# A change to a kernel

A Trainium2 kernel in raw Bass. Each change is traced through the code before it is run; then its result is given, and at the end why.

## The inputs

From the reference program:

~~~python
D_MODEL = 1024
BATCH = 1
SEQ = 512
DEPTH = 1
CTX_LEN = 256
GRID_W = 64
ROPE_BASE = 10000.0
NORM_EPS = 1e-6
DA_HEADS = 4
DA_QK_DIM = 64
DA_V_DIM = 2 * DA_QK_DIM
DA_WIDTH = DA_HEADS * DA_V_DIM
Q_BLOCK = 128
GLA_HEADS = 4
GLA_K_DIM = 64
GLA_V_DIM = 128
GLA_WIDTH = GLA_HEADS * GLA_V_DIM
GLA_GATE_RANK = 16
GLA_GATE_TAU = 16.0
GLA_CHUNK = 64
MIX_WIDTH = DA_WIDTH + GLA_WIDTH
IN_PROJ_SIZES = (DA_HEADS * 2 * DA_QK_DIM, DA_HEADS * 2 * DA_QK_DIM, DA_WIDTH,
                 GLA_HEADS * GLA_K_DIM, GLA_HEADS * GLA_K_DIM, GLA_WIDTH, GLA_WIDTH,
                 GLA_GATE_RANK, GLA_GATE_RANK)
IN_PROJ_DIM = sum(IN_PROJ_SIZES)
N_GROUPS = 4
EXPERTS_PER_GROUP = 8
N_EXPERTS = N_GROUPS * EXPERTS_PER_GROUP
TOP_K = 2
EXPERT_HIDDEN = 512
DISPATCH_BLOCK = 128
DEPTH_2 = 2
N_BRANCHES = 3
NA_HEADS = 8
NA_HEAD_DIM = 64
NA_WIDTH = NA_HEADS * NA_HEAD_DIM
NA_WIN_H = 8
NA_WIN_W = 16
GM_GROUPS = 4
GM_CHUNK = 128
GM_GROUP_DIM = 128
MLA_HEADS = 8
MLA_Q_RANK = 256
def setup_inputs(seed=0):
    out = dict(first_inputs(seed))
    for name, value in second_inputs(seed + 1).items():
        if name != "x":
            out[name + "_2"] = value
    return out
def setup_inputs(seed=0):
    import zlib
    import numpy as np
    out = dict(_drawn_inputs(seed))
    spreads = {}
    factors = {'norm_mix_g': 7.044,
     'norm_ffn_g': 3.747,
     'da_lambda': 8.0,
     'da_subln_g': 8.0,
     'gla_gate_b': 5.829,
     'gla_norm_g': 8.0,
     'router_group_b': 8.0,
     'router_expert_b': 7.042,
     'final_norm_g': 2.71,
     'ctx_2': 3.259,
     'g_norm1_2': 8.0,
     'g_norm2_2': 4.594,
     'na_q_gain_2': 8.0,
     'na_k_gain_2': 8.0,
     'na_rpb_2': 34.104,
     'gm_ln_g_2': 8.0,
     'gm_ln_b_2': 8.0,
     'gm_b_s_2': 8.0,
     'mla_cq_gain_2': 8.0,
     'mla_ckv_gain_2': 8.0,
     'mla_q_gain_2': 8.0,
     'mla_k_gain_2': 8.0}
    for name, (base, spread) in spreads.items():
        noise = np.random.default_rng([zlib.crc32(name.encode()), seed]).standard_normal(out[name].shape)
        drawn = base * np.exp(spread * noise) if base else spread * noise
        out[name] = jnp.asarray(drawn.astype(out[name].dtype))
    for name, factor in factors.items():
        out[name] = (out[name] * factor).astype(out[name].dtype)
    return out
~~~

## The kernel

This version passes the check below. Parts that the changes do not touch are left out, as marked.

~~~python
import math
from contextlib import ExitStack
import numpy as np
import concourse.bass as bass
from concourse import mybir
F32 = mybir.dt.float32
F32R = mybir.dt.float32r
I32 = mybir.dt.int32
U32 = mybir.dt.uint32
ALU = mybir.AluOpType
ACT = mybir.ActivationFunctionType
AX = mybir.AxisListType.X
P = 128
D = 1024
KT = D // P
TL, TC = 4, 2
TA = TL + TC
NTOK = TA * P
CHUNK = 64
EPS = 1e-6
# ... lines 21 to 24 left out
PW = IN1
# ... lines 26 to 29 left out
C_ID, C_TF, C_TB, C_BLK, C_US, C_CH = 0, 128, 256, 384, 512, 640
# ... lines 31 to 66 left out
class Plan:
    def __init__(self, n, owners):
        self.mm0, self.own, self.val = n["mm"], owners, []
        for o in owners:
            if o != "-":
                n[o] += 1
            self.val.append(n.get(o, 0))
        n["mm"] += len(owners)
    def done(self, i):
        return self.mm0 + i + 1
def program(nc, I, out):
    ctx = ExitStack()
    with ctx:
# ... lines 80 to 86 left out
        def sem(name):
            return ctx.enter_context(nc.semaphore(name))
        ring = sb("ring", [P, 2 * HALF])
        xl = sb("xl", [P, TA, D])
        hT = sb("hT", [P, KT * NTOK])
        pj = sb("pj", [P, TA * PW])
        cst = sb("consts", [P, C_N])
        small = sb("small", [P, 1296])
        Z = sb("Z", [P, 10700])
        ps = ctx.enter_context(nc.psum_tensor("ps", [P, 8 * BANK], F32))
        hT_hi, hT_lo = over("hT_hi", "hT", 0, 6144), over("hT_lo", "pj", 12288, 6144)
        h1_hi, h1_lo = over("h1_hi", "pj", 6144, 6144), over("h1_lo", "xl", 0, 6144)
        w_hi, w_lo = over("w_hi", "Z", 0, 4096), over("w_lo", "Z", 4096, 4096)
        hm_lo = over("hm_lo", "xl", 0, 6144)
# ... lines 101 to 103 left out
        pjt = pj[:, :].rearrange("p (t n) -> p t n", t=TA)
        def bank(b, n=BANK):
            return ps[:, b * BANK:b * BANK + n]
        def C(at, n=P):
            return cst[:, at:at + n]
        ident = C(C_ID)
        cols = small[:, 0:R_ALL]
        modc = small[:, 252:540].rearrange("p (l n) -> p l n", l=3)
        Ac = small[:, 540:636].rearrange("p (l w n k) -> p l w n k", l=3, w=2, n=2)
        st = small[:, 640:1240]
        xspill = nc.dram_tensor("xspill", (P, TA * D), F32, kind="Internal").ap()
        modp = nc.dram_tensor("modp", (3, 2, 6 * D), F32, kind="Internal").ap()
        modd = nc.dram_tensor("modd", (3, 2, 6 * D), F32, kind="Internal").ap()
        hTd = nc.dram_tensor("hTd", (P, KT * NTOK), F32, kind="Internal").ap()
        xnd = nc.dram_tensor("xnd", (TL * P, D), F32, kind="Internal").ap()
        rowtok = nc.dram_tensor("rowtok", (NBLK * CAP, 1), I32, kind="Internal").ap()
        ybuf = nc.dram_tensor("ybuf", (NBLK * CAP, D), F32, kind="Internal").ap()
        stage_done = sem("stage_done")
        mm_done, evac_a, evac_v = sem("mm_done"), sem("evac_a"), sem("evac_v")
        EV = {"a": evac_a, "v": evac_v}
        slot_in = [sem("slot0_in"), sem("slot1_in")]
        params_in, cols_in, mod_st = sem("params_in"), sem("cols_in"), sem("mod_st")
# ... lines 126 to 132 stand in the diff
        mring_in = [sem(f"merge_slot{i}_in") for i in range(4)]
        r_ok = sem("r_ok")
        modq_in, modq_T = sem("modq_in"), sem("modq_T")
        mod_done, mod_out, modT_done, modc_ok = sem("mod_done"), sem("mod_out"), sem("modT_done"), sem("modc_ok")
        modb_ok, modd_in, cols_done, cols_ok = sem("modb_ok"), sem("modd_in"), sem("cols_done"), sem("cols_ok")
        x_in = sem("x_in")
        silu_c = sem("silu_c")
        sumsq, var, std, xn_ok = sem("sumsq"), sem("var"), sem("std"), sem("xn_ok")
        s_done, s_free_v = sem("s_done"), sem("s_free_v")
        mx_ok, e_ok, a_ok, t_done = sem("mx_ok"), sem("e_ok"), sem("a_ok"), sem("t_done")
        et_a, et_v, o_done, y_ok = sem("et_a"), sem("et_v"), sem("o_done"), sem("y_ok")
        prep_done, prep_a, prep_v = sem("prep_done"), sem("prep_a"), sem("prep_v")
        v2a, a2v, v2p, prm = sem("v2a"), sem("a2v"), sem("v2p"), sem("prm")
        out_in, gate_in = sem("out_in"), sem("gate_in")
        rparams, zero_ok, rowz, idx_ok = sem("rparams"), sem("zero_ok"), sem("rowz"), sem("idx_ok")
        scat, rows_in, xg_in, xn_st = sem("scat"), sem("rows_in"), sem("xg_in"), sem("xn_st")
        w_used = [sem(f"w_used{m}") for m in range(3)]
        w_in_ = [sem(f"w_in{m}") for m in range(6)]
        xt_done, xt_a, xt_v, silu_ok = sem("xt_done"), sem("xt_a"), sem("xt_v"), sem("silu_ok")
        hu_ok, ht_done, ht_a = sem("hu_ok"), sem("ht_done"), sem("ht_a")
        y_a, y_v, y_out, yg_free = sem("y_a"), sem("y_v"), sem("y_out"), sem("yg_free")
        prm2, rp_ok, rp_in, tb_free, tb_ok = sem("prm2"), sem("rp_ok"), sem("rp_in"), sem("tb_free"), sem("tb_ok")
        tb_in = [sem("tb_in0"), sem("tb_in1")]
        spill, unspill = sem("spill"), sem("unspill")
        y_stored = sem("y_stored")
        ex_used, ybz = sem("ex_used"), sem("ybz")
        yg_in, fng_in = [sem("yg_in0"), sem("yg_in1")], sem("fng_in")
        def tally():
            return {k: 0 for k in ("mm", "a", "v", "fence", "chunk", "ss", "var", "std", "xn", "at", "a2v", "v2a", "v2p", "prm")}
        def fence(eng, n):
            eng.drain().then_inc(stage_done, 1)
            n["fence"] += 4
            eng.wait_ge(stage_done, n["fence"])
        def load_chunk(sp, n, dst, src, rel):
            c = n["chunk"]
            if rel[c % 2]:
                sp.wait_ge(mm_done, rel[c % 2])
            o = (c % 2) * HALF
            sp.dma_start(dst(ring[:, o:o + HALF]), src).then_inc(slot_in[c % 2], 16)
# ... lines 172 to 186 left out
        def mod_slot(c):
            if c < EARLY:
                return pj[:, HALF * c:HALF * c + HALF], mod_in[c], 16
# ... lines 190 to 230 left out
        def pe_mod_turn(pe, layers):
            for l in layers:
                pe.wait_ge(modr_in[l], 16)
                nc.tensor.transpose(bank(l, 96), modr[0:96, P * l:P * l + P], ident[0:96, 0:96]).then_inc(modT_done, 1)
            for l in layers:
                pe.wait_ge(modc_ok, l + 1)
                nc.tensor.transpose(bank(3 + l, P)[0:96, :], modc[:, l, :], ident).then_inc(modT_done, 1)
# ... lines 238 to 249 left out
        def act_mod_turn(act, layers):
            for i, l in enumerate(layers):
                act.wait_ge(modT_done, 2 * layers[0] + len(layers) + i + 1)
                act.activation(modr[0:96, P * l:P * l + P], bank(3 + l, P)[0:96, :], ACT.Copy).then_inc(modb_ok, 1)
# ... lines 254 to 256 left out
        def sp_first(sp):
            sp.dma_start(cst[:, :], I["cst"]).then_inc(params_in, 16)
            sp.dma_start(xl[:, 0:TL, :], I["x"][0].rearrange("(t p) d -> p t d", p=P)).then_inc(x_in, 16)
            sp.dma_start(xl[:, TL:TA, :], I["ctx"][0].rearrange("(t p) d -> p t d", p=P)).then_inc(x_in, 16)
            for c in range(EARLY):
                load_mod(sp, c)
        def pe_first(pe):
# ... lines 264 to 273 left out
            nc.tensor.transpose(bank(5, 32), modq, ident[0:32, 0:32]).then_inc(modq_T, 1)
        def act_first(act, n):
            act.wait_ge(cols_done, 1)
            act.activation(cols, bank(0, R_ALL), ACT.Copy).then_inc(cols_ok, 1)
# ... lines 278 to 282 left out
        def dve_first(dve, n):
            dve_stats(dve, n, TA)
            for t in range(TA):
                nc.vector.tensor_scalar(XE(t), xl[:, t, :], st[:, 32 + t:33 + t], None, ALU.mult).then_inc(xn_ok, 1)
# ... lines 287 to 317 left out
        junk = Z[:, 0:D]
        xn = [Z[:, D:2 * D], Z[:, 2 * D:3 * D]]
        def plan_norm(n, nt):
            return Plan(n, "av" * nt)
        def pe_norm(pe, n, nt, keep=None):
            p = plan_norm(n, nt)
            for t in range(nt):
                pe.wait_ge(xn_ok, n["xn"] + t + 1)
# ... lines 326 to 336 left out
        def act_stats(act, n, nt):
# ... lines 338 to 341 left out
            last.then_inc(sumsq, 1)
            n["var"] += 1
            act.wait_ge(var, n["var"])
            act.activation(st[:, 24:24 + nt], st[:, 8:8 + nt], ACT.Sqrt).then_inc(std, 1)
        def act_norm(act, n, nt, l, m, early=False):
# ... lines 347 to 350 left out
            for t in range(nt):
                i = 2 * t
                act.wait_ge(mm_done, p.done(i))
                for k in range(4):
                    last = act.activation(hTk[:, k, 128 * t:128 * t + 128], bank(i % 4)[:, 128 * k:128 * k + 128], ACT.Identity,
                                          scale=Ac[:, l, t // TL, m, k:k + 1],
                                          bias=modc[:, l, 48 * (t // TL) + 24 * m + k:48 * (t // TL) + 24 * m + k + 1])
                last.then_inc(evac_a, 1)
        def dve_stats(dve, n, nt):
            n["ss"] += 1
            dve.wait_ge(sumsq, n["ss"])
            nc.vector.tensor_scalar(st[:, 8:8 + nt], st[:, 16:16 + nt], 1.0 / D, EPS, ALU.mult, ALU.add).then_inc(var, 1)
# ... lines 363 to 366 left out
        def dve_norm(dve, n, nt, l, m, keep=None, early=False):
# ... lines 368 to 370 left out
            for t in range(nt + 1):
                if t < nt and not early:
                    if t >= 2 and keep is None:
                        dve.wait_ge(mm_done, p.done(2 * t - 3))
                    dst = xn[t % 2] if keep is None else keep(t)
                    nc.vector.tensor_scalar(dst, xl[:, t, :], st[:, 32 + t:33 + t], None, ALU.mult).then_inc(xn_ok, 1)
                if t >= 1:
# ... lines 378 to 380 left out
                    for k in range(4):
                        kk = 4 + k
# ... lines 383 to 477 left out
        def pe_attn(pe, n, heads, units):
# ... lines 479 to 506 left out
            def transp(i):
# ... lines 508 to 512 left out
                E = A.E(i, 0)
# ... lines 514 to 547 left out
        def prep_out(eng, A, j, who):
# ... lines 549 to 553 left out
            dst = (kT if side == "k" else qT)[h % 2][0:rows_, 128 * ts[0]:128 * ts[-1] + 128]
# ... lines 555 to 569 left out
        def act_attn(act, n, heads, units):
            A = Attn(n, heads, units)
            def exps(i):
                u = units[i]
                k0 = 128 * u["keys"][0]
                for m in range(A.nm):
# ... lines 576 to 579 left out
                    E = A.E(i, m)[:, k0:768]
                    src = E if u["bias"] is not None else ps[:, 1024 * (g % 2) + k0:1024 * (g % 2) + 768]
                    act.activation(E, src, ACT.Exp, bias=stat(i, m), scale=1.0 if u["bias"] is not None else u["scale"],
                                   accum_out=stat(i, 2 + m)).then_inc(e_ok, 1)
# ... lines 584 to 599 left out
        def dve_attn(dve, n, heads, units, lam=None, tables=None):
            A = Attn(n, heads, units)
            def maxima(i):
                u = units[i]
                k0 = 128 * u["keys"][0]
                for m in range(A.nm):
# ... lines 606 to 608 left out
                    if u["bias"] is not None:
                        if i >= A.depth:
                            dve.wait_ge(t_done, A.t[i - A.depth][1])
                        E = A.E(i, m)
# ... lines 613 to 618 left out
                    nc.vector.tensor_scalar(stat(i, m), stat(i, 6 + m), -1.0 if u["bias"] is not None else -u["scale"],
                                            None, ALU.mult).then_inc(mx_ok, 1)
# ... lines 621 to 663 left out
            def src(h):
                return lambda side, t: pjt[:, t, (DK if side == "k" else DQ) + 128 * h:(DK if side == "k" else DQ) + 128 * h + 128]
# ... lines 666 to 684 left out
        def rms_heads(eng, who, n, tiles, view, H, dh, gain, mul=1.0, at=0):
# ... lines 686 to 893 left out
        def each_states(eng, n, who):
            p = plan_st(n)
            for ci in range(12):
                if p.own[ci] == who:
                    eng.wait_ge(mm_done, p.done(ci))
                    dst = Z[:, 512 * ci:512 * ci + 512]
# ... lines 900 to 1075 left out
        def dve_route(dve, n):
# ... lines 1077 to 1102 left out
            V.tensor_tensor(g, g, bc(sc(0), NG), ALU.subtract).then_inc(v2a, 1)
# ... lines 1104 to 1122 left out
            V.tensor_tensor(sc(5), sc(4), sc(3), ALU.subtract).then_inc(v2a, 1)
# ... lines 1124 to 1134 left out
            dve.wait_ge(mm_done, p.done(2))
# ... lines 1136 to 1246 left out
        def act_moe(act):
            nit = trips(act)
            with act.Fori(0, nit) as i:
                act.wait_ge(xt_done, 2 * i + 3)
                for k in range(4):
                    last = act.activation(xgT[:, k, :], bank(0)[:, 128 * k:128 * k + 128], ACT.Identity,
                                          scale=fA[:, k:k + 1], bias=fsh[:, k:k + 1])
# ... lines 1254 to 1257 left out
                act.activation(hd, bank(4), ACT.Copy).then_inc(ht_a, 1)
                act.wait_ge(w_used[2], i + 2)
                act.wait_ge(y_out, 16 * i + 16)
                act.activation(yo[:, 0:512], bank(5), ACT.Copy).then_inc(y_a, 1)
# ... lines 1262 to 1288 left out
        def dve_comb(dve, n):
            n["gate"] += 32
            dve.wait_ge(gate_in, n["gate"])
            for t in range(TL):
# ... lines 1293 to 1300 left out
                nc.vector.tensor_tensor(xl[:, t, :], xl[:, t, :], y0, ALU.add).then_inc(yg_free, 1)
        def act_final(act, n):
            act.wait_ge(yg_free, TL)
            for t in range(TL):
                act.activation(junk, xl[:, t, :], ACT.Square, accum_out=st[:, t:t + 1])
                act.drain()
            act.activation(st[:, 16:20], st[:, 0:4], ACT.Copy).then_inc(sumsq, 1)
            n["var"] += 1
            act.wait_ge(var, n["var"])
            act.activation(st[:, 24:28], st[:, 8:12], ACT.Sqrt).then_inc(std, 1)
        def dve_final(dve, n):
            n["ss"] += 1
            dve.wait_ge(sumsq, n["ss"])
            nc.vector.tensor_scalar(st[:, 8:12], st[:, 16:20], 1.0 / D, EPS, ALU.mult, ALU.add).then_inc(var, 1)
            n["std"] += 1
            dve.wait_ge(std, n["std"])
            nc.vector.reciprocal(st[:, 32:36], st[:, 24:28])
            dve.drain()
            for t in range(TL):
                nc.vector.scalar_tensor_tensor(xl[:, t, :], xl[:, t, :], st[:, 32 + t:33 + t], fng, ALU.mult, ALU.mult)
        TQ = (ALLT, LAT)
# ... lines 1322 to 1325 left out
        wsr = Z[:, 10188:10700].rearrange("p (g q) -> p g q", g=4)
        wsT = Z[:, 8076:8588]
        rpt = Z[:, 7948:8076]
        tbt = [Z[:, 6144:7936], hT[:, 0:1792], hT[:, 1792:3584], Z[:, 6144:7936]]
        Qf = hT[:, 0:4608].rearrange("p (t n) -> p t n", t=TA)
        cqT = Z[:, 0:1536].rearrange("p (k n) -> p k n", k=2)
# ... lines 1332 to 1347 stand in the diff
                for half in range(2):
                    off = (l * 120 + (2 * q + h) * 15 + 1 - half) * 64 * P + 63
                    src = bass.AP(tensor=rpbd, offset=off, ap=[[P - 1, 64], [64 * P, 14], [1, 64]])
                    pool.dma_start(t4[64 * half:64 * half + 64, h], src).then_inc(tb_in[q % 2], 16)
        def make_table(pool, l, q, h):
# ... lines 1353 to 1355 left out
            pool.tensor_tensor(t3, t3, C(C_NM, 64).unsqueeze(1).broadcast_to([P, 14, 64]), ALU.mult)
            pool.drain()
            last = pool.tensor_tensor(t3, t3, C(C_NB, 64).unsqueeze(1).broadcast_to([P, 14, 64]), ALU.add)
# ... lines 1359 to 1362 left out
        class Proj:
            def __init__(self, n, l):
                self.fp, self.hu = n.get("fp", 0), n.get("hu", 0)
                self.plan = plan_lin(n, BL2[l])
                self.pieces, self.used, i, halves = [], [], 0, self.hu
                for j, (c0, c1, ts, _) in enumerate(BL2[l]):
                    for k0, k1 in ((0, 4), (4, 8)) if c1 - c0 > 256 else ((0, 8),):
                        self.pieces.append((j, k0, k1, i))
                        if k1 == KT:
                            self.used.append((mm_done, self.plan.done(i + len(ts) - 1)))
                        else:
                            halves += 1
# ... lines 1375 to 1384 stand in the diff
                             I["w_in_2"][l][P * k0:P * k1, c0:c1].rearrange("(k p) n -> p k n", p=P)).then_inc(proj_in[x % 2], 16)
            sp.wait_ge(*R.used[-1])
            sp.wait_ge(*R.used[-2])
            rel[0] = rel[1] = 0
        def proj_width(l, R, x):
            j, k0, k1, _ = R.pieces[x]
            return (k1 - k0) * (BL2[l][j][1] - BL2[l][j][0])
        def proj_round(act, n, l, R, x):
            if x >= len(R.pieces):
                return
            w = proj_width(l, R, x)
            act.wait_ge(proj_in[x % 2], 16 * (len(R.pieces) // 2 * l + x // 2 + 1))
            if x >= 2:
                act.wait_ge(*R.used[x - 2])
# ... lines 1399 to 1406 stand in the diff
                n["wr"] = n.get("wr", 0) + 1
                pool.wait_ge(wr_ok, n["wr"])
                pool.tensor_tensor(WP[x % 2][1][:, 0:w], raw[x % 2][:, 0:w], WP[x % 2][0][:, 0:w], ALU.subtract).then_inc(w_lo_ok, 1)
        def pe_proj(pe, n, l):
            R = Proj(n, l)
            for x, (j, k0, k1, g0) in enumerate(R.pieces):
# ... lines 1413 to 1415 left out
                for i, t in enumerate(ts, g0):
                    if k0 == 0 and i >= 8:
                        pe.wait_ge(evac_a, R.plan.val[i - 8])
                    for k in range(k0, k1):
                        last = three(bank(i % 8, c1 - c0), hhk[:, k, P * t:P * t + P], hmk[:, k, P * t:P * t + P],
# ... lines 1421 to 1423 left out
                    elif t == ts[-1]:
                        last.then_inc(half_used, 1)
# ... lines 1426 to 1429 left out
        def act_project(act, n, l):
# ... lines 1431 to 1435 left out
            for j, (c0, c1, ts, _) in enumerate(BL2[l]):
# ... lines 1437 to 1439 left out
                for m, t in enumerate(ts):
                    if j == 5 and m == 2:
                        rms_heads(act, "a", n, ALLT, hv(CKV, 1, 128), 1, 128, ckg)
                    act.wait_ge(mm_done, p.done(i))
                    f = ACT.Gelu if c0 in (GU, GMV) else ACT.Copy
# ... lines 1445 to 1452 left out
                elif j == 3:
                    n["var"] += 1
                    act.wait_ge(var, n["var"])
# ... lines 1456 to 1458 left out
        def dve_project(dve, n, l):
# ... lines 1460 to 1466 left out
            dve.wait_ge(prm2, 16 * 7 * (l + 1))
# ... lines 1468 to 1489 left out
            V.tensor_scalar(st[:, 260:260 + nt], st[:, 200:200 + nt], 1.0 / 512, EPS, ALU.mult, ALU.add).then_inc(var, 1)
# ... lines 1491 to 1510 left out
        def na_spec(l):
            return dict(tq=TQ[l], rows=[slice(0, 64), slice(64, 128)], tiled=True, scale=64 ** -0.5, E=EBN, ET=ETN,
# ... lines 1513 to 1516 left out
                        bias=lambda p, x, t: tbt[p][:, 896 * x + 64 * (6 - 2 * t):896 * x + 64 * (6 - 2 * t) + 512],
                        v=lambda p, x, kt: pjt[:, kt, NV + 128 * p + 64 * x:NV + 128 * p + 64 * x + 64],
                        y=lambda p, t: pjt[:, t:t + 2, NQ + P * p:NQ + P * p + P])
        def mla_spec(l):
            return dict(tq=TQ[l], rows=[slice(0, 96), slice(0, 96)], tiled=False, scale=96 ** -0.5, E=EBM, ET=ETM,
# ... lines 1522 to 1526 left out
                        bias=None,
                        v=lambda p, x, kt: pjt[:, kt, 128 * (2 * p + x) + 64:128 * (2 * p + x) + 128],
                        y=lambda p, t: pjt[:, t:t + 2, GMV + P * p:GMV + P * p + P])
        class Pairs:
# ... lines 1531 to 1582 left out
            def weights(self, u, x):
                E = self.S["E"][u % len(self.S["E"])][x]
# ... lines 1585 to 1643 left out
                        last = nc.tensor.transpose(b[:, P * i:P * i + P], S["src"](c[1], c[2], t, *c[4:]), ident)
# ... lines 1645 to 1681 left out
        def chunk_out(eng, A, ci, who):
            c = A.chunks[ci]
            dst, src, gain = A.target(ci)
# ... lines 1685 to 1693 left out
        def act_pairs(act, n, S):
            A = Pairs(n, S)
            def exps(u, x):
                act.wait_ge(mx_ok, A.mx0 + 2 * u + (2 if S["tiled"] else x + 1))
                E, bias = A.weights(u, x), stat2(u, 0, x)
# ... lines 1699 to 1721 left out
        def dve_pairs(dve, n, S, tables=None):
# ... lines 1723 to 1736 left out
                    nc.vector.tensor_tensor_reduce(A.weights(u, x)[:, 0:512], A.lat(u, x), S["bias"](p, x, t), 1.0, stat2(u, 5, x),
                                                   ALU.add, ALU.max, stat2(u, 6, x))
# ... lines 1739 to 1741 left out
                nc.vector.tensor_scalar(stat2(u, 0, x), stat2(u, 6, x), -S["scale"], None, ALU.mult).then_inc(mx_ok, 1)
                if tables is not None and x == 1 and (u + 1 == A.U or A.ups[u + 1][0] != p):
                    dve.drain().then_inc(tb_free, 1)
            def sums(u):
# ... lines 1746 to 1751 left out
                nc.vector.reciprocal(stat2(u, 4), tot).then_inc(r_ok, 1)
# ... lines 1753 to 1766 left out
        def pool_pairs(pool, n, S, l):
# ... lines 1768 to 1772 left out
            for u in range(A.U):
                pool.wait_ge(r_ok, A.r0 + u + 1)
                for x in range(2):
                    E = A.weights(u, x)
# ... lines 1777 to 1789 left out
        def pe_gm(pe, n, l):
            p = plan_gm(n, l)
            pe.wait_ge(prm2, 16 * 7 * (l + 1))
# ... lines 1793 to 1801 left out
        def act_gm(act, n, l):
            p = plan_gm(n, l)
            act.wait_ge(mm_done, p.done(0))
            act.activation(wsT, bank(7), ACT.Copy).then_inc(evac_a, 1)
        def dve_gm(dve, n, l):
            p = plan_gm(n, l)
            for i, t in enumerate(TQ[l]):
                dve.wait_ge(mm_done, p.done(1 + i))
# ... lines 1810 to 1824 left out
        def each_t(eng, n, who, pairs):
            p = plan_t(n, pairs)
            for i in range(len(p.own)):
                if p.own[i] == who:
                    eng.wait_ge(mm_done, p.done(i))
# ... lines 1830 to 1878 left out
        def sp_merge(sp, n, rel, l, f0):
            p = merge_counts(n, l)
            nt = len(TQ[l])
            for x in range(18):
                j, y = x // 3, x % 3
                nb, b = j // 3, j % 3
                if x >= 4:
                    j0, y0 = (x - 4) // 3, (x - 4) % 3
                    if y0 == 2:
                        sp.wait_ge(mm_done, p.done(2 * nt * (j0 + 1) - 1))
# ... lines 1889 to 1894 left out
                if x == 0:
                    sp.wait_ge(mm_done, rel[0])
                if x == 1:
                    sp.wait_ge(stage_done, f0 + 4 * 9)
# ... lines 1899 to 1903 left out
        def merge_round(act, p, l, j, y):
# ... lines 1905 to 1908 left out
            if j:
                if y == 0:
                    act.wait_ge(half_used, p.hu + j)
                else:
                    act.wait_ge(mm_done, p.done(2 * len(TQ[l]) * j - 2))
            act.activation(wm_hi[:, 2048 * y:2048 * y + 2048], mring[x % 4], ACT.Copy).then_inc(wr_ok, 1)
        def pool_merge(pool, n, l):
            merge_counts(n, l)
            for j in range(6):
                for y in range(2):
                    n["wr"] += 1
                    pool.wait_ge(wr_ok, n["wr"])
                    pool.tensor_tensor(wm_lo[:, 2048 * y:2048 * y + 2048], mring[(3 * j + y) % 4], wm_hi[:, 2048 * y:2048 * y + 2048],
                                       ALU.subtract).then_inc(w_lo_ok, 1)
        def pe_merge(pe, n, l):
            p = merge_counts(n, l)
            nt = len(TQ[l])
            def half(y, k0, b, t):
                for k in range(4):
                    last = three(bank(b), hhk[:, k0 + k, P * t:P * t + P], hmk[:, k0 + k, P * t:P * t + P],
                                 WM2[y][0][:, k, :], WM2[y][1][:, k, :], k0 + k == 0, k0 + k == KT - 1)
                return last
            for j in range(6):
# ... lines 1932 to 1936 left out
                last.then_inc(half_used, 1)
# ... lines 1938 to 1949 left out
        def act_merge(act, n, l):
            p = merge_counts(n, l)
            act.wait_ge(unspill, 32 * (l + 1))
            act.activation(hT_hi[:, 0:3072], hT[:, 0:3072], ACT.Copy).then_inc(hh_back[0], 1)
# ... lines 1954 to 1956 left out
            for u in range(6 * nt):
                if u % nt == 0:
                    merge_round(act, p, l, u // nt + 1, 0)
                act.wait_ge(mm_done, p.done(2 * u))
# ... lines 1961 to 1965 left out
        def dve_merge(dve, n, l):
# ... lines 1967 to 1969 left out
            nc.vector.tensor_copy(hT_hi[:, 3072:6144], hT[:, 3072:6144]).then_inc(hh_back[1], 1)
            for u in range(6 * nt):
# ... lines 1972 to 1974 left out
                dve.wait_ge(mm_done, p.done(2 * u + 1))
                a = acc[:, t, 512 * nb:512 * nb + 512]
                dst = a if b == 0 else mtmp[u % 2]
                nc.vector.tensor_tensor(dst, sg[u % 2], bank(6 + u % 2), ALU.mult).then_inc(evac_v, 1)
                if b:
                    dve.drain()
                    nc.vector.tensor_tensor(a, a, mtmp[u % 2], ALU.add)
        hhk = hT_hi[:, :].rearrange("p (k n) -> p k n", k=KT)
# ... lines 1983 to 2065 stand in the diff
        yacc = pj[:, 0:6144].rearrange("p (t n) -> p t n", t=TA)
        rl = [Z[:, 8192:8704], Z[:, 8704:9216]]
        sqr = [Z[:, 9216:9728], Z[:, 9728:10240]]
        FH = D * 4 // 512
        class Ffn:
            def __init__(self, n, l):
                self.base = {k: n.get(k, 0) for k in ("fr", "fo", "fh", "fp")}
# ... lines 2073 to 2090 left out
            def last(self, x):
                return self.plan.done(self.pieces[x][3][-1][0])
        def sp_ffn(sp, n, rel, l):
            F = Ffn(n, l)
            for x, (kind, hb, half, _) in enumerate(F.pieces):
                if x >= 4:
                    sp.wait_ge(w_lo_ok, F.base["fp"] + x - 3)
                elif rel[x // 2]:
                    sp.wait_ge(mm_done, rel[x // 2])
# ... lines 2100 to 2105 left out
            rel[0] = rel[1] = 0
        def pe_ffn(pe, n, l):
            F = Ffn(n, l)
            for x, (kind, hb, half, groups) in enumerate(F.pieces):
# ... lines 2110 to 2112 left out
                for i, what in groups:
# ... lines 2114 to 2118 left out
                    if kind == "h":
                        m, (c0, c1) = what
                        W = [w[x % 2].rearrange("p (k n) -> p k n", k=KT)[:, :, P * (m % 2):P * (m % 2) + P] for w in (WHI, WLO)]
                        for k in range(KT):
                            for a, r in ((0, hhk), (0, hlk), (1, hhk)):
                                last = nc.tensor.matmul(bank(i % 8, c1 - c0), W[a][:, k, :], r[:, k, c0:c1],
                                                        start=(k == 0 and r is hhk and a == 0), stop=(k == KT - 1 and a == 1))
# ... lines 2126 to 2134 left out
        def act_ffn(act, n, l):
            F = Ffn(n, l)
            def split(x):
# ... lines 2138 to 2142 left out
                act.activation(WHI[x % 2], raw[x % 4], ACT.Copy).then_inc(w_hi_ok, 1)
            split(0)
            split(1)
            for x, (kind, hb, half, groups) in enumerate(F.pieces):
                if kind == "h":
                    for i, (m, (c0, c1)) in groups:
                        act.wait_ge(mm_done, F.plan.done(i))
# ... lines 2150 to 2155 left out
                        act.activation(H1[hb % 2][0][:, m, c0:c1], r, ACT.Square).then_inc(h1_hi_ok, 1)
                split(x + 2)
# ... lines 2158 to 2161 left out
            act.dma_start(xl[:, 0:nt, :].rearrange("p t d -> p (t d)"), xspill[:, 0:nt * D]).then_inc(x_back, 16)
        def dve_ffn(dve, n, l):
            F = Ffn(n, l)
            seen = F.base["fh"]
            def split(x):
# ... lines 2167 to 2169 left out
                nc.vector.tensor_tensor(WLO[x % 2], raw[x % 4], WHI[x % 2], ALU.subtract).then_inc(w_lo_ok, 1)
            split(0)
            split(1)
            for x, (kind, hb, half, groups) in enumerate(F.pieces):
                for i, what in groups:
                    if kind == "h":
# ... lines 2176 to 2183 left out
                        nc.vector.tensor_tensor(H1[hb % 2][1][:, m, c0:c1], q, H1[hb % 2][0][:, m, c0:c1], ALU.subtract).then_inc(h1_lo_ok, 1)
                    else:
                        dve.wait_ge(mm_done, F.plan.done(i))
# ... lines 2187 to 2193 left out
                split(x + 2)
# ... lines 2195 to 2200 left out
            for t in TQ[l]:
                nc.vector.tensor_tensor(xl[:, t, :], xl[:, t, :], yacc[:, t, :], ALU.add)
        def WO2(l):
            return [(0, 512, TQ[l], "v"), (512, 1024, TQ[l], "v")]
        def acc_pairs(l):
            return [(acc[:, t, P * k:P * k + P], hTk[:, k, P * t:P * t + P]) for t in TQ[l] for k in range(KT)]
        STAGES2 = 14
# ... lines 2208 to 2214 stand in the diff
            plan_turn(n, 4, TQ[l])
            sp_lin(sp, n, rel, I["mla_w_uq_2"][l], BUQ(l))
            sp_lin(sp, n, rel, I["mla_w_ukv_2"][l], BUKV)
            A = Pairs(n, mla_spec(l))
            sp.wait_ge(t_done, A.t0 + A.last_prep + 1)
            sp.dma_start(hT[:, 0:4608], hTd[:, 0:4608]).then_inc(unspill, 16)
            sp_merge(sp, n, rel, l, f0)
            plan_t(n, acc_pairs(l))
            sp_lin(sp, n, rel, I["w_out_2"][l], WO2(l))
            sp.wait_ge(stage_done, f0 + 4 * 10)
            sp.dma_start(xl[:, :, :].rearrange("p t d -> p (t d)"), xspill).then_inc(x_back, 16)
            plan_split(n, len(TQ[l]))
            sp_ffn(sp, n, rel, l)
            n["fence"] = f0 + 4 * STAGES2
# ... lines 2229 to 2236 stand in the diff
            pool.wait_ge(spill, 16 * (l + 1))
            pool_pairs(pool, n, na_spec(l), l)
            for _ in range(6):
                fence(pool, n)
            plan_gm(n, l)
            plan_t(n, cqkv_pairs(l))
            plan_turn(n, 4, TQ[l])
            plan_lin(n, BUQ(l))
            plan_lin(n, BUKV)
            pool_pairs(pool, n, mla_spec(l), l)
            fence(pool, n)
            pool_merge(pool, n, l)
            fence(pool, n)
            plan_t(n, acc_pairs(l))
# ... lines 2251 to 2257 stand in the diff
        def pe_layer(pe, n, l):
            pe_norm_split(pe, n, TA, 0)
            fence(pe, n)
            pe_proj(pe, n, l)
            fence(pe, n)
            pe_pairs(pe, n, na_spec(l))
# ... lines 2264 to 2278 left out
            for s in hh_back:
# ... lines 2280 to 2360 left out
        def _(sp):
            n, rel = tally(), [0, 0]
# ... lines 2363 to 2369 left out
            sp.wait_ge(stage_done, 4 * 10)
# ... lines 2371 to 2373 left out
            sp.wait_ge(stage_done, 4 * 11)
            for x in range(2):
                load_expert(sp, 0, x, slice(x, x + 1))
            for t in range(TL):
                sp.wait_ge(xn_ok, TA + t + 1)
# ... lines 2379 to 2381 left out
            sp.wait_ge(stage_done, 4 * 13)
# ... lines 2383 to 2385 left out
            sp.wait_ge(stage_done, 4 * 16)
            sp.dma_start(xl[:, TL:TA, :], I["ctx_2"][0].rearrange("(t p) d -> p t d", p=P)).then_inc(x_in, 16)
# ... lines 2388 to 2390 left out
            sp.wait_ge(stage_done, F)
            sp.dma_start(out[0].rearrange("(t p) d -> p t d", p=P), xl[:, 0:TL, :]).then_inc(out_in, 16)
            sp.wait_ge(out_in, 16)
        @block.gpsimd
        def _(pool):
            n = tally()
            pool.dma_start(lamt, I["da_lambda"][0].rearrange("a d -> (a d)").partition_broadcast(P)).then_inc(prm, 16)
            pool.dma_start(subln, I["da_subln_g"][0].partition_broadcast(P)).then_inc(prm, 16)
            pool.dma_start(glag, I["gla_norm_g"][0].partition_broadcast(P)).then_inc(prm, 16)
# ... lines 2400 to 2407 left out
            pool.memset(hT[:, 0:D], 0.0).then_inc(zero_ok, 1)
            pool.wait_ge(zero_ok, 1)
            for r in range(NE * CAP, NBLK * CAP, P):
                pool.dma_start(ybuf[r:r + P, :], hT[:, 0:D]).then_inc(ybz, 16)
# ... lines 2412 to 2423 left out
            pool.dma_start(fng, I["final_norm_g"].partition_broadcast(P)).then_inc(fng_in, 16)
# ... lines 2425 to 2577 left out
~~~

## The check

Each version is built for the chip and then run in the instruction-level simulator with its race detector on. The run must end, and the outputs must be finite and agree with the reference within bounds. A version can fail by a data race, a semaphore race, a deadlock, NaN or inf, wrong values, a read of memory that it has not written, or a refusal by the build. The simulator fills memory that was never written with NaN and refuses most reads of bytes that still belong to an earlier tile.

## Change 1, to the kernel above

~~~diff
--- before.py
+++ after.py
@@ -126,7 +126,8 @@
         modr_in, mod_in = [sem(f"modr{l}_in") for l in range(3)], [sem(f"mod_slot{i}_in") for i in range(6)]
         raw_in, w_hi_ok, w_lo_ok = [sem(f"raw_slot{i}_in") for i in range(4)], sem("w_hi_ok"), sem("w_lo_ok")
         hh_ok, ht_tmp, h1_read, out_read, h1_hi_ok, h1_lo_ok = (sem(x) for x in ("hh_ok", "ht_tmp", "h1_read", "out_read", "h1_hi_ok", "h1_lo_ok"))
-        hl_ok, half_used, hh_back = sem("hl_ok"), sem("half_used"), [sem("hh_back_a"), sem("hh_back_v")]
+        rstd_ok, xn_p, ht_tmp_v, hh_v = sem("rstd_ok"), sem("xn_p"), sem("ht_tmp_v"), sem("hh_v")
+        half_used, hh_back = sem("half_used"), [sem("hh_back_a"), sem("hh_back_v")]
         wr_ok = sem("wr_ok")
         proj_in = [sem("proj_slot0_in"), sem("proj_slot1_in")]
         x_out, x_back = sem("x_out"), sem("x_back")
@@ -1332,16 +1333,17 @@
         ckT = Z[:, 1536:2304].rearrange("p (k n) -> p k n", k=1)
         rpbd = nc.dram_tensor("rpbd", (2, 120, 64 * P), F32, kind="Internal")
         def pool_params2(pool, l):
+            pool.memset(rpt, 0.0).then_inc(rp_ok, 1)
+        def sp_params2(sp, l):
             for dst, name in ((lng, "gm_ln_g_2"), (lnb, "gm_ln_b_2"), (cqg, "mla_cq_gain_2"), (ckg, "mla_ckv_gain_2"),
                               (qg, "mla_q_gain_2"), (kg, "mla_k_gain_2")):
-                pool.dma_start(dst, I[name][l].partition_broadcast(P)).then_inc(prm2, 16)
-            pool.dma_start(wsr, I["gm_w_s_2"][l].rearrange("g p q -> p g q")).then_inc(prm2, 16)
-            pool.memset(rpt, 0.0).then_inc(rp_ok, 1)
-            pool.wait_ge(rp_ok, l + 1)
-            pool.dma_start(rpt[0:120, 48:79], I["na_rpb_2"][l].rearrange("h r c -> (h r) c")).then_inc(rp_in, 16)
-            pool.wait_ge(rp_in, 32 * l + 16)
-            pool.dma_start(rpbd.ap()[l].rearrange("r (m n) -> r m n", n=P), rpt[0:120, :].unsqueeze(1).broadcast_to([120, 64, P])).then_inc(rp_in, 16)
-            pool.wait_ge(rp_in, 32 * l + 32)
+                sp.dma_start(dst, I[name][l].partition_broadcast(P)).then_inc(prm2, 16)
+            sp.dma_start(wsr, I["gm_w_s_2"][l].rearrange("g p q -> p g q")).then_inc(prm2, 16)
+            sp.wait_ge(rp_ok, l + 1)
+            sp.dma_start(rpt[0:120, 48:79], I["na_rpb_2"][l].rearrange("h r c -> (h r) c")).then_inc(rp_in, 16)
+            sp.wait_ge(rp_in, 32 * l + 16)
+            sp.wait_ge(x_out, 16 * (2 * l + 1))
+            sp.dma_start(rpbd.ap()[l].rearrange("r (m n) -> r m n", n=P), rpt[0:120, :].unsqueeze(1).broadcast_to([120, 64, P])).then_inc(rp_in, 16)
         def load_table(pool, l, q):
             t4 = tbt[q].rearrange("p (h j c) -> p h j c", h=2, j=14)
             for h in range(2):
@@ -1375,10 +1377,13 @@
                             self.used.append((half_used, halves))
                     i += len(ts)
                 n["fp"], n["hu"] = self.fp + len(self.pieces), halves
-        def sp_proj(sp, n, l, rel):
+        def sp_proj(sp, n, l, rel, f0):
             R = Proj(n, l)
             for x, (j, k0, k1, _) in enumerate(R.pieces):
                 c0, c1 = BL2[l][j][:2]
+                if x == 2:
+                    sp.wait_ge(stage_done, f0)
+                    sp_params2(sp, l)
                 if x >= 2:
                     sp.wait_ge(w_lo_ok, R.fp + x - 1)
                 sp.dma_start(raw[x % 2][:, 0:(k1 - k0) * (c1 - c0)].rearrange("p (k n) -> p k n", n=c1 - c0),
@@ -1399,8 +1404,10 @@
             act.activation(WP[x % 2][0][:, 0:w], raw[x % 2][:, 0:w], ACT.Copy).then_inc(wr_ok, 1)
         def pool_proj(pool, n, l):
             R = Proj(n, l)
-            load_table(pool, l, 0)
             for x in range(len(R.pieces)):
+                if x == 2:
+                    pool.wait_ge(rp_in, 32 * l + 32)
+                    load_table(pool, l, 0)
                 if x in (4, 5):
                     make_table(pool, l, 0, x - 4)
                 w = proj_width(l, R, x)
@@ -1983,83 +1990,106 @@
         hlk = hT_lo[:, :].rearrange("p (k n) -> p k n", k=KT)
         hmk = hm_lo[:, :].rearrange("p (k n) -> p k n", k=KT)
         XM = lambda t: pj[:, D * t:D * t + D]
-        NTMP = [[Z[:, 6144 - 3072 * m + 512 * i:6656 - 3072 * m + 512 * i] for i in range(3)] for m in range(2)]
+        NTMP = lambda i: Z[:, 512 * i:512 * i + 512]
+        JUNK = [pj[:, 6144 + D * i:7168 + D * i] for i in range(4)]
         def plan_split(n, nt):
             p = Plan(n, "-" * (2 * nt))
             p.g0 = n.get("split", 0)
-            n["split"] = p.g0 + 2 * nt
+            n["split"] = p.g0 + nt
             return p
         def pe_norm_split(pe, n, nt, m):
             p = plan_split(n, nt)
-            src = XM if m == 0 else lambda t: xn[t % 2]
             for t in range(nt):
-                pe.wait_ge(xn_ok, n["xn"] + t + 1)
+                if t % 2 == 0:
+                    pe.wait_ge(xn_ok, n["xn"] + t // 2 + 1)
+                else:
+                    pe.wait_ge(xn_p, p.g0 // 2 + t // 2 + 1)
                 for h in range(2):
                     i = 2 * t + h
                     if i >= 8:
-                        pe.wait_ge(ht_tmp, p.g0 + i - 7)
+                        pe.wait_ge((ht_tmp, ht_tmp_v)[h], p.g0 + t - 3)
                     for k in range(4):
                         last = nc.tensor.transpose(bank(i % 8)[:, 128 * k:128 * k + 128],
-                                                   src(t)[:, 512 * h + 128 * k:512 * h + 128 * k + 128], ident)
+                                                   XM(t)[:, 512 * h + 128 * k:512 * h + 128 * k + 128], ident)
                     last.then_inc(mm_done, 1)
-            n["xn"] += nt
+            n["xn"] += nt // 2
         def act_norm_split(act, n, nt, l, m):
             p = plan_split(n, nt)
-            n["xn"] += nt
             act.dma_start(xspill[:, 0:nt * D], xl[:, 0:nt, :].rearrange("p t d -> p (t d)")).then_inc(x_out, 16)
-            for t in range(nt):
-                act.activation(junk, xl[:, t, :], ACT.Square, accum_out=st[:, t:t + 1])
+            for t in range(nt // 2):
+                act.activation(JUNK[0], xl[:, t, :], ACT.Square, accum_out=st[:, t:t + 1])
                 act.drain()
-            act.activation(st[:, 16:16 + nt], st[:, 0:nt], ACT.Copy).then_inc(sumsq, 1)
+            act.activation(st[:, 16:16 + nt // 2], st[:, 0:nt // 2], ACT.Copy).then_inc(sumsq, 1)
             n["var"] += 1
             act.wait_ge(var, n["var"])
             act.activation(st[:, 24:24 + nt], st[:, 8:8 + nt], ACT.Sqrt).then_inc(std, 1)
-            for i in range(2 * nt):
-                t, h = i // 2, i % 2
-                act.wait_ge(mm_done, p.done(i))
-                if i >= 3:
-                    act.wait_ge(hl_ok, p.g0 + i - 2)
+            for t in range(nt):
+                act.wait_ge(mm_done, p.done(2 * t))
                 for k in range(4):
-                    kk = 4 * h + k
-                    c = 48 * (t // TL) + 24 * m + kk
-                    last = act.activation(NTMP[m][i % 3][:, 128 * k:128 * k + 128], bank(i % 8)[:, 128 * k:128 * k + 128], ACT.Identity,
-                                          scale=Ac[:, l, t // TL, m, kk:kk + 1], bias=modc[:, l, c:c + 1])
+                    c = 48 * (t // TL) + 24 * m + k
+                    last = act.activation(NTMP(2 * t)[:, 128 * k:128 * k + 128], bank(2 * t % 8)[:, 128 * k:128 * k + 128], ACT.Identity,
+                                          scale=Ac[:, l, t // TL, m, k:k + 1], bias=modc[:, l, c:c + 1])
                 last.then_inc(ht_tmp, 1)
                 act.drain()
-                act.activation(hhk[:, 4 * h:4 * h + 4, 128 * t:128 * t + 128], NTMP[m][i % 3].rearrange("p (k n) -> p k n", k=4),
-                               ACT.Copy).then_inc(hh_ok, 1)
+                act.activation(hhk[:, 0:4, 128 * t:128 * t + 128], NTMP(2 * t).rearrange("p (k n) -> p k n", k=4), ACT.Copy).then_inc(hh_ok, 1)
             act.wait_ge(x_out, 16 * (2 * l - 1 + m))
+        def norm_rest(eng, m, g0, i):
+            t, h = i // 2, i % 2
+            lo = (hmk, hlk)[m]
+            eng.wait_ge((hh_ok, hh_v)[h], g0 + t + 1)
+            eng.tensor_tensor(lo[:, 4 * h:4 * h + 4, 128 * t:128 * t + 128], NTMP(i).rearrange("p (k n) -> p k n", k=4),
+                              hhk[:, 4 * h:4 * h + 4, 128 * t:128 * t + 128], ALU.subtract)
         def dve_norm_split(dve, n, nt, l, m):
             p = plan_split(n, nt)
-            lo = (hmk, hlk)[m]
+            V = nc.vector
+            na = nt // 2
+            V.memset(st[:, 40:41], 0.0)
+            dve.drain()
+            for t in range(na, nt):
+                V.tensor_tensor_reduce(JUNK[1 + t - na], xl[:, t, :], xl[:, t, :], 1.0, st[:, 40:41], ALU.mult, ALU.add, st[:, 16 + t:17 + t])
+            dve.drain()
             n["ss"] += 1
             dve.wait_ge(sumsq, n["ss"])
-            nc.vector.tensor_scalar(st[:, 8:8 + nt], st[:, 16:16 + nt], 1.0 / D, EPS, ALU.mult, ALU.add).then_inc(var, 1)
+            V.tensor_scalar(st[:, 8:8 + nt], st[:, 16:16 + nt], 1.0 / D, EPS, ALU.mult, ALU.add).then_inc(var, 1)
             n["std"] += 1
             dve.wait_ge(std, n["std"])
-            nc.vector.reciprocal(st[:, 32:32 + nt], st[:, 24:24 + nt])
+            V.reciprocal(st[:, 32:32 + nt], st[:, 24:24 + nt]).then_inc(rstd_ok, 1)
             dve.drain()
-            def rest(u):
-                for h in range(2):
-                    i = 2 * u + h
-                    dve.wait_ge(hh_ok, p.g0 + i + 1)
-                    nc.vector.tensor_tensor(lo[:, 4 * h:4 * h + 4, 128 * u:128 * u + 128], NTMP[m][i % 3].rearrange("p (k n) -> p k n", k=4),
-                                            hhk[:, 4 * h:4 * h + 4, 128 * u:128 * u + 128], ALU.subtract).then_inc(hl_ok, 1)
+            def scale(t):
+                V.tensor_scalar(XM(t), xl[:, t, :], st[:, 32 + t:33 + t], None, ALU.mult).then_inc(xn_ok, 1)
+            scale(0)
+            scale(2)
+            for t in range(nt):
+                if t == 1 and nt > 4:
+                    scale(4)
+                dve.wait_ge(mm_done, p.done(2 * t + 1))
+                for k in range(4):
+                    kk = 4 + k
+                    c = 48 * (t // TL) + 24 * m + kk
+                    last = V.tensor_scalar(NTMP(2 * t + 1)[:, 128 * k:128 * k + 128], bank((2 * t + 1) % 8)[:, 128 * k:128 * k + 128],
+                                           Ac[:, l, t // TL, m, kk:kk + 1], modc[:, l, c:c + 1], ALU.mult, ALU.add)
+                last.then_inc(ht_tmp_v, 1)
+                dve.drain()
+                V.tensor_copy(hhk[:, 4:8, 128 * t:128 * t + 128], NTMP(2 * t + 1).rearrange("p (k n) -> p k n", k=4)).then_inc(hh_v, 1)
             if m == 0:
-                for t in range(nt):
-                    nc.vector.tensor_scalar(XM(t), xl[:, t, :], st[:, 32 + t:33 + t], None, ALU.mult).then_inc(xn_ok, 1)
-                dve.drain()
                 dve.wait_ge(x_out, 16 * (2 * l - 1))
-                for t in range(nt):
-                    rest(t)
-                return
-            for t in range(nt + 1):
-                if t < nt:
-                    if t >= 2:
-                        dve.wait_ge(mm_done, p.done(2 * t - 3))
-                    nc.vector.tensor_scalar(xn[t % 2], xl[:, t, :], st[:, 32 + t:33 + t], None, ALU.mult).then_inc(xn_ok, 1)
-                if t >= 1:
-                    rest(t - 1)
+                dve.wait_ge(xn_p, (p.g0 + nt) // 2)
+            for i in range(2, 2 * nt, 3):
+                norm_rest(dve, m, p.g0, i)
+        def pool_norm_split(pool, n, nt, l, m):
+            p = plan_split(n, nt)
+            n["rstd"] = n.get("rstd", 0) + 1
+            pool.wait_ge(rstd_ok, n["rstd"])
+            for t in range(1, nt, 2):
+                pool.tensor_scalar(XM(t), xl[:, t, :], st[:, 32 + t:33 + t], 1.0, ALU.mult, ALU.mult).then_inc(xn_p, 1)
+            n["xn"] += nt // 2
+            if m == 0:
+                pool.drain()
+                pool.wait_ge(x_out, 16 * (2 * l - 1))
+                pool.wait_ge(xn_ok, n["xn"])
+            for i in range(2 * nt):
+                if i % 3 != 2:
+                    norm_rest(pool, m, p.g0, i)
         WHI = [w_hi[:, 2048 * i:2048 * i + 2048] for i in range(2)]
         WLO = [w_lo[:, 2048 * i:2048 * i + 2048] for i in range(2)]
         H1 = [[h[:, 3072 * i:3072 * i + 3072].rearrange("p (m n) -> p m n", m=4) for h in (h1_hi, h1_lo)] for i in range(2)]
@@ -2208,7 +2238,7 @@
         def sp_layer(sp, n, rel, l):
             f0 = n["fence"]
             plan_split(n, TA)
-            sp_proj(sp, n, l, rel)
+            sp_proj(sp, n, l, rel, f0)
             Pairs(n, na_spec(l))
             plan_gm(n, l)
             plan_t(n, cqkv_pairs(l))
@@ -2229,8 +2259,8 @@
         def plan_attn(n, heads, units):
             Attn(n, heads, units)
         def pool_layer(pool, n, l):
-            plan_split(n, TA)
             pool_params2(pool, l)
+            pool_norm_split(pool, n, TA, l + 1, 0)
             fence(pool, n)
             pool_proj(pool, n, l)
             fence(pool, n)
@@ -2251,7 +2281,7 @@
             fence(pool, n)
             fence(pool, n)
             plan_lin(n, WO2(l))
-            plan_split(n, len(TQ[l]))
+            pool_norm_split(pool, n, len(TQ[l]), l + 1, 1)
             fence(pool, n)
             Ffn(n, l)
             fence(pool, n)
~~~

### Trace

1. The hunks in diff order.
   - Semaphores: `hl_ok` goes; `rstd_ok`, `xn_p`, `ht_tmp_v` and `hh_v` arrive.
   - Parameters: seven `prm2` loads and the `rpt`/`rpbd` transfers move from Pool to SP. The memset stays on Pool.
   - `sp_proj` takes `f0` and calls `sp_params2` at x=2. `pool_proj` calls `load_table` at x=2 after `rp_in`.
   - Norm split: `NTMP(i)` is Z[512i..], `JUNK` is pj[6144..10240), `XM` serves both m, and `split` counts nt instead of 2nt.
   - PE alternates `xn_ok`/`xn_p`. ACT takes the even banks and half the squares. DVE takes the odd banks and the other half. Pool scales odd tiles and writes two thirds of `lo`.
   - Layer calls: `pool_norm_split` replaces `plan_split` at both places.

2. Does the parameter chain close? At l=0 Pool memsets `rpt` (`rp_ok`=1). SP waits `rp_ok`>=1, loads, waits `rp_in`>=16, then stores. Pool waits 32 before `load_table`. At l=1 the values are 2, 48 and 64. SP's extra wait, `x_out`>=16(2l+1), is 16 or 48. ACT issues one spill per norm, so 48 is the third, at the start of layer 1. SP waits `stage_done` f0 before writing parameters, so old readers have finished. No wait in this chain needs a later SP instruction, so no cycle is visible.

3. Space in Z: `NTMP(11)` ends at 6144. `tbt[0]` starts at 6144, `rpt` at 7948 and `wsr` at 10188. The printed ranges are disjoint. `JUNK` ends at 10240, below `hT_lo` at pj 12288, and `XM` ends at 6144. At m=1 `yacc` uses pj[0..6144) only after the fence.

4. Statistics with nt=6: ACT writes st 0..2 and copies them to 16..18. DVE writes 19..21 from tiles 3, 4 and 5. With nt=4 the halves are 2 and 2. The zero initial value at st 40 is memset and drained, and the `tensor_tensor_reduce` argument order matches the call in `dve_pairs`. DVE drains, then waits `sumsq`, before reading 16..21. The Trainium skill's VectorE page says a same-engine read after write is not safe without a wait, and the drains stand in those places. The values are right.

5. Does DVE read tiles 4 and 5 at l=0 before `ctx_2` has landed? The new reduces run before DVE's `sumsq` wait, which formerly gave it the order through ACT. SP loads those tiles after `stage_done` 64 with `x_in`. Who waits on `x_in`, and whether a fence follows, is in left-out lines. This remains a risk and is not counted as a finding.

6. Banks and PE: for t>=4 PE waits `ht_tmp` or `ht_tmp_v` >= g0+t-3, the evacuation of tile t-4 in that half. For t=5 this is g0+2, the second evacuation (tile 1), and banks 10%8=2 and 11%8=3 were tile 1's. ACT reads even banks only and DVE odd banks only, so no pair shares a bank.

7. Scaled-tile counts: DVE increments `xn_ok` for tiles 0, 2 and 4, and PE expects base+1, +2, +3. Pool increments `xn_p` for 1, 3 and 5, and PE expects g0/2+1 to +3. For nt=4 both give 2. DVE scales tile 4 at loop t=1, before PE needs it, so no deadlock arises.

8. m=0 writes `lo` = `hmk`, which lies over xl[0..6144). Every reader of xl must be finished. For the spill, both engines wait `x_out`. ACT's squares precede `rstd_ok` through `sumsq`. DVE, before its own writes, waits `xn_p` >= (g0+nt)/2, which at l=0 is 3, all of Pool's scales. That side closes.

9. The other side: Pool must wait for DVE's scales. Its line is `pool.wait_ge(xn_ok, n["xn"])` after `n["xn"] += nt // 2`. What is the base? `xn_ok` has counted since the first norm: `dve_first` adds TA=6, and SP waits `xn_ok` up to TA+4=10 in the MoE part. So at the start of the layer the semaphore stands at 10 or more, and "all three scales done" is 13. Pool's `n` is its own `tally()`, starting at 0. The plan helpers printed that Pool could call do not help: `plan_norm` is only `Plan(n, "av" * nt)`, `Plan` touches mm, a and v, and `plan_split` touches split. The additions to xn are in the norm bodies of other engines. Pool's former layer code never used it. On the printed lines Pool waits for 3, already met. Some left-out lines of Pool's block could set the base, but none printed does.

10. Does another wait give that order anyway? Pool's first rest, i=0, waits `hh_ok`>=g0+1. That follows PE's tile 0, so `scale(0)` is done. It writes k=0..3 at flat columns 0, 768, 1536 and 2304. Column 2304 lies in tile 2, [2048,3072). `scale(2)` is DVE's second scale, and nothing on the hh_ok chain includes it.

11. Next, i=1 (t=0, h=1) waits `hh_v`>=g0+1. It writes columns 3072, 3840, 4608 and 5376, each 128 wide. 4608 lies in tile 4, [4096,5120). In DVE's loop the order is copy for t=0 with `hh_v`, then at t=1 `scale(4)`. So `hh_v` fires before `scale(4)` reads tile 4, and Pool's subtract may write the same bytes meanwhile. The `x_out` wait concerns only the DMA, and the drain only Pool. With the stale value nothing orders the write against that read.

12. The remaining places. At m=1 `lo` is pj[12288..], so no xl overlap occurs. ACT waits `x_out` 16(2l+2) at the end, before the FFN's h1_lo reuses xl. For nt=6 DVE's rests are i=2, 5, 8, 11 and Pool has the other eight, disjoint and complete. Pool's operands are all in SBUF, and the `tensor_scalar` pointer is fp32. These close.

13. Weighing: the values, banks and counts hold. What remains is Pool's `xn_ok` wait, which from the printed tally is short by the ten earlier increments and leaves `scale(2)` and `scale(4)` racing with the `hmk` writes. Beside it stands DVE's early read of the context tiles. Both would show as unordered accesses to xl. A base set in left-out lines would rescue the first. The forecast is a data race.

Verdict before the run: it fails with a data race (chance of passing: 35 in 100).

### Result

The version failed with a data race.

~~~text
RaceCondition: Single-core race (core 0)
WRITE(hm_lo_55) without proper synchronization with prior op READ(xl) which is DVE instruction #644, but this WRITE is only synchronized with DVE instructions through #643.
Prior Instruction I-19276 : DVE TensorScalarPtr out=[dt.float32@pj_set+2048:[[18624, 128], [1, 1024]]] in=[dt.float32@xl_set+2048:[[6144, 128], [1, 1024]], dt.float32@small_set+674:[[1296, 128], [1, 1]]] op0=AluOpType.mult reverse0=False op1=AluOpType.bypass reverse1=False apply_transpose=False is_tensor_scalar_addr=False is_scalar_tensor_tensor=False is_tensor_tensor_scan=False negate_second_output=False  update:S[xn_ok]++1
Current Instruction I-699 :  PL TensorTensor wait:S[hh_ok]>=1 out=[dt.float32r@hm_lo_55_set:[[6144, 128], [768, 4], [1, 128]]] in=[dt.float32@Z_set:[[10700, 128], [1, 512]], dt.float32r@hT_hi_49_set:[[6144, 128], [768, 4], [1, 128]]] op=AluOpType.subtract 
~~~

## Trying a fix

Steps 9 to 11 found this fault. The later access is Pool's first `norm_rest`, which waits `hh_ok`>=1 and writes `hm_lo_55`. DVE #644, the read of `xl_set+2048` into `pj_set+2048`, is `scale(2)`. Pool's stale `n["xn"]` leaves it unordered. A repair needs a wait with a correct base covering all three scales.

~~~diff
--- before.py
+++ after.py
@@ -2083,9 +2083,8 @@
             for t in range(1, nt, 2):
                 pool.tensor_scalar(XM(t), xl[:, t, :], st[:, 32 + t:33 + t], 1.0, ALU.mult, ALU.mult).then_inc(xn_p, 1)
-            n["xn"] += nt // 2
             if m == 0:
                 pool.drain()
                 pool.wait_ge(x_out, 16 * (2 * l - 1))
-                pool.wait_ge(xn_ok, n["xn"])
+                pool.wait_ge(hh_v, p.g0 + 2)
             for i in range(2 * nt):
                 if i % 3 != 2:
~~~

The second `hh_v` increment comes from DVE's copy at t=1, behind `scale(0)`, `scale(2)`, `scale(4)` and a drain, and its base `p.g0` is kept by `plan_split` on Pool too. It needs only Pool's scale of tile 1, already issued, so no cycle arises. The early DVE read of tiles 4 and 5 came before the reported write and was not reported. Faults later in the layer, around `JUNK`, `NTMP` or SP's moved parameter loads, may still have been hidden; a pass is likelier than not. Chance of passing: 77 in 100.

The patched version passed the check.

The pass confirms that waiting for the second `hh_v` increment orders Pool's `hmk` writes after all three DVE scales; it was not run on a chip. The patch cures the fault but adds more order than needed: Pool's first subtracts no longer overlap DVE's evacuation and copy for tile 1. The try's "It needs only Pool's scale of tile 1" holds for Pool's own work alone: the increment also needs PE's transposes of tile 1, and these wait for nothing that Pool does later. Some lines of Pool's block are left out, but the message bears the stale base out: a wait that counted the ten or more earlier increments and all three scales would have ordered `scale(2)` before the write.

## Why change 1 failed

An absolute wait on a semaphore that is never reset or lowered, as `xn_ok` here, has to include every earlier increment; this follows from the code's arithmetic. Before the change DVE itself wrote `hmk`, after its own scales and a drain, so no semaphore count of the scales was needed. The Trainium skill's architecture overview calls unsynchronised access by independent engines a real hazard. A chip could feed overwritten `xl` values into `XM`; the closest case is `scale(4)`.

The trace in hindsight. The forecast was right. Steps 9 and 10 decided it, and the message names the pair that step 10 found. Step 11's tile 4 overlap recounts correctly, but the message does not show it.

Step 9 rested partly on left-out lines for Pool's base; the message agrees with it. Step 5's doubt about reading `ctx_2` early also rested on left-out lines. The patched version keeps that code and passes, which settles it for the simulator's check only. The parameter chain of step 2 and the bank and count checks of steps 6 and 7 likewise stay in the patched version.

To carry over. When an engine newly waits on a semaphore that earlier phases also increment, start from that engine's own tally and confirm its base includes every earlier increment. Where the guarded write aliases another buffer, map its columns to the reads still outstanding.
